# A change to a kernel

A Trainium2 kernel in Tile. Each change is traced through the code before it is run; then its result is given, and at the end why.

## The inputs

From the reference program:

~~~python
D_MODEL = 1024
BATCH = 1
SEQ = 512
DEPTH = 1
DEC_BATCH = 8
DEC_SEQ = 4
PAST_LEN = 1024
PAGE_SIZE = 128
HEAD_DIM = 64
NSA_HEADS = 8
NSA_KV_HEADS = 2
NSA_GROUP = NSA_HEADS // NSA_KV_HEADS
CMP_LEN = 32
CMP_STRIDE = 16
CMP_RATIO = CMP_LEN // CMP_STRIDE
CMP_HIDDEN = 64
SLC_BLOCK = 64
SLC_RATIO = SLC_BLOCK // CMP_STRIDE
N_SELECT = 16
WINDOW = 512
Q_BLOCK = 128
N_KV_SLOTS = 6
GLA_HEADS = 4
GLA_DK = 64
GLA_DV = 128
GLA_LOWRANK = 16
GLA_NORMALIZER = 16.0
GLA_CHUNK = 32
N_BUCKETS = 32
MAX_DISTANCE = 128
D_FF = ((8 * D_MODEL + 767) // 768) * 256
D_PLE = 256
EPS = 1e-6
NEG_INF = -1e30
FORCED_SCORE = 1e9
NSA_Q_DIM = NSA_HEADS * HEAD_DIM
NSA_KV_DIM = N_KV_SLOTS * NSA_KV_HEADS * HEAD_DIM
NSA_GATE_DIM = 3 * NSA_HEADS
GLA_QK_DIM = GLA_HEADS * GLA_DK
GLA_V_DIM = GLA_HEADS * GLA_DV
MIX_WIDTH = NSA_Q_DIM + GLA_V_DIM
IN_SPLITS = (NSA_Q_DIM, NSA_KV_DIM, NSA_GATE_DIM, GLA_QK_DIM, GLA_QK_DIM, GLA_V_DIM, GLA_LOWRANK, GLA_V_DIM)
IN_DIM = sum(IN_SPLITS)
~~~

The reference program's inputs, by name, type and shape:

~~~text
x_prompt: float32 [1, 512, 1024]
x_sample: float32 [8, 4, 1024]
cache_nsa_kv: float32 [1, 80, 128, 4, 2, 64]
cache_win_kv: float32 [1, 8, 512, 2, 2, 64]
state_gla: float32 [1, 8, 4, 64, 128]
page_table: int32 [8, 8]
p_prompt: float32 [1, 1, 512, 256]
p_sample: float32 [1, 8, 4, 256]
norm_mix: float32 [1, 1024]
w_in: float32 [1, 1024, 2856]
cmp_pe: float32 [1, 2, 32, 64]
cmp_w1: float32 [1, 2, 2048, 64]
cmp_w2: float32 [1, 2, 64, 64]
w_gk: float32 [1, 16, 256]
b_gk: float32 [1, 256]
gla_norm: float32 [1, 128]
w_o: float32 [1, 1024, 1024]
norm_ffn: float32 [1, 1024]
w_gate: float32 [1, 1024, 2816]
w_up: float32 [1, 1024, 2816]
w_down: float32 [1, 2816, 1024]
w_ple: float32 [1, 256, 1024]
norm_ple: float32 [1, 1024]
w_ple_gate: float32 [1, 1024, 1024]
rel_bias: float32 [32, 8]
norm_final: float32 [1024]
~~~

## The kernel

This version passes the check below. Parts that the changes do not touch are left out, as marked.

~~~python
from contextlib import ExitStack, nullcontext
import numpy as np
import concourse.bass as bass
import concourse.tile as tile
from concourse import mybir
from concourse._compat import with_exitstack
F32 = mybir.dt.float32
F32R = mybir.dt.float32r
I32 = mybir.dt.int32
AF = mybir.ActivationFunctionType
ALU = mybir.AluOpType
AX = mybir.AxisListType
D = 1024
SEQ = 512
NB = 8
# ... lines 16 to 22 stand in the diff
EPS = 1e-6
BIG = 1e30
FM_GLA = ("qg0", "qg1", "kg0", "kg1", "gg0", "gg1", "gg2", "gg3", "gl")
FM_NSA = ("kc", "vc", "ks", "kw", "q0", "q1", "q2", "q3")
FM = FM_GLA + FM_NSA
@with_exitstack
def kernel_body(ctx: ExitStack, tc: tile.TileContext, i: dict, o: dict):
    nc = tc.nc
    PE, ACT, DVE, POOL, SP = nc.tensor, nc.scalar, nc.vector, nc.gpsimd, nc.sync
    PSUM = bass.MemoryType.PSUM
    def pool(name, bufs=1, space=None, stack=ctx, side=None):
        kw = {"reuse_waits": "tile"}
        if space is not None:
            kw["space"] = space
        if side is not None:
            kw["side"] = side
        return stack.enter_context(tc.tile_pool(name=name, bufs=bufs, **kw))
    cst = pool("cst")
    wp = pool("wp")
    drp = pool("drp", space=bass.MemoryType.DRAM)
    psp = pool("psp", bufs=2, space=PSUM)
    pe, sp = [None], [None]
    def mm(out, lhsT, rhs, start=True, stop=True):
        pe[0] = PE.matmul(out, lhsT, rhs, start=start, stop=stop)
    def proj_ps(name="pj"):
        return psp.tile([128, 512], F32, name=name, tag="pj")
    def load_x(t, hf):
        c0, c1 = HALF[hf]
        for k in range(0, KT, 4):
            SP.dma_start(t[:, k:k + 4, c0:c1], i["xT"][:, k:k + 4, c0:c1])
    def const(name, shape, dtype=F32, src=None):
        t = cst.tile(list(shape), dtype, name="c_" + name)
        SP.dma_start(t, i[name] if src is None else src)
# ... lines 56 to 60 left out
    gcols = cst.tile([128, 4, KT], F32, name="gcols")
# ... lines 62 to 65 left out
    def gather_page(dst, n, src):
        POOL.indirect_dma_start(out=dst, out_offset=None, in_=src.rearrange("a p c -> (a p) c"),
                                in_offset=bass.IndirectOffsetOnAxis(ap=pidx[:, n:n + 1], axis=0))
    def load_page(dst, n, src):
        def go():
            v = SP.value_load(pt[0:1, n:n + 1], min_val=0, max_val=src.shape[0] - 1)
            return SP.dma_start(dst, src[bass.ds(v, 1)].rearrange("a p c -> p (a c)"))
        if len(issued) < 4:
            issued.append(go())
        else:
            with tc.issue_after(issued[-4].ins):
                issued.append(go())
    third, count = [], [0, 0]
    def fetch(src, n):
        own, b = (third[0], 1) if third and count[1] % 3 == 0 else (wp, 2)
        raw = own.tile([128, 1024], F32, name="wraw", bufs=b)
        count[1] += 1
        sp[0] = SP.dma_start(raw[:, :n], src)
        return raw
    def load_w(src, n, lo=None, dst=None, raw=None):
        raw = fetch(src, n) if raw is None else raw
        if dst is None:
            count[0] += 1
# ... lines 89 to 95 stand in the diff
            DVE.tensor_sub(wl[:, :n], raw[:, :n], wh[:, :n])
        return wh, wl
    def acc3(ps, n, w, wk, xh, xl, xk, hf, start, stop):
        c0, c1 = HALF[hf]
        wh, wl = w
        s = slice(wk * 128, (wk + 1) * 128)
        mm(ps[:, :n], wh[:, s], xh[:, xk, c0:c1], start=start, stop=False)
        mm(ps[:, :n], wh[:, s], xl[:, xk, c0:c1], start=False, stop=False)
        mm(ps[:, :n], wl[:, s], xh[:, xk, c0:c1], start=False, stop=stop)
    def proj(src, nk, xh, xl, hf, w):
        c0, c1 = HALF[hf]
        ps = proj_ps()
        for k in range(nk):
            acc3(ps, c1 - c0, w, k, xh, xl, k, hf, k == 0, k == nk - 1)
# ... lines 110 to 140 left out
    def norm_split(scr, h, bc, hf, g, xh, xl):
        c0, c1 = HALF[hf]
        n = c1 - c0
        r = scr.tile([128, 288], F32, name="nrs", bufs=2)
        ACT.copy(r[:, :n], bc[:, :n])
        for k in range(KT):
            t = scr.tile([128, 288], F32, name="xn", bufs=3)
            gk = gcols[:, g, k:k + 1]
            last = (POOL if k % 2 else DVE).tensor_tensor(t[:, :n], h[:, k, c0:c1], r[:, :n], op=ALU.mult)
            ACT.activation(xh[:, k, c0:c1], t[:, :n], AF.Copy, scale=gk)
            dve = DVE.scalar_tensor_tensor(xl[:, k, c0:c1], t[:, :n], gk, xh[:, k, c0:c1], op0=ALU.mult, op1=ALU.subtract)
# ... lines 152 to 155 left out
    op_ = pool("op", stack=nsa)
    qF = op_.tile([128, NB, 32], F32, name="qF")
    POOL.memset(qF, 0.0)
    KTl = op_.tile([128, NB, 72], F32, name="KTl")
    VT = op_.tile([72, NB, 128], F32, name="VT")
    VCH = op_.tile([32, 2, 2, 64], F32R, name="VCH")
    GT = op_.tile([128, 4, 24], F32, name="GT")
    gate = [op_.tile([128, 4], F32, name=f"gate{z}") for z in range(2)]
# ... lines 164 to 169 stand in the diff
    VHL = ak.tile([128, 4, 4, 2, 64], F32R, name="VHL")
    bia = ak.tile([128, 2496], F32, name="bia")
    band = bia[:, 0:2048].rearrange("p (h c) -> p h c", h=8)
    cb = bia[:, 2048:2496].rearrange("p (h c) -> p h c", h=8)
    rowv = ak.tile([128, 1], F32, name="rowv")
    psa = pool("psa", space=PSUM, stack=att_)
    def g1(name="g1"):
        return psa.tile([128, 512], F32, name=name, tag="sc", bufs=SC)
    xpool = ctx.enter_context(ExitStack())
    xp = pool("xp", stack=xpool, side="right")
    inp = ctx.enter_context(ExitStack())
    xh = xp.tile([128, KT, TT], F32R, name="xh")
    xl = xp.tile([128, KT, TT], F32R, name="xl")
    gx = pool("gx", stack=inp, side="right")
    xt = gx.tile([128, KT * TT], F32, name="x", tag="x")
    x = xt.rearrange("p (k t) -> p k t", k=KT)
    cpool = ctx.enter_context(ExitStack())
    cp = pool("cp", stack=cpool, side="right")
    first = ctx.enter_context(ExitStack())
    np_ = pool("np", stack=first)
    tp_ = pool("tp", stack=first)
# ... lines 191 to 194 left out
    ident = const("ident", (128, 128))
    r_vc = fetch(i["win_fm"][FM.index("vc")], 1024)
    for hf in range(2):
        c0, c1 = HALF[hf]
# ... lines 199 to 218 left out
    SP.dma_start(r31, i["rel"][31:32, :].to_broadcast([128, 8]))
# ... lines 220 to 222 left out
    DVE.tensor_scalar(rel, rel, relm[:, 0:1], relm[:, 1:2], op0=ALU.mult, op1=ALU.add)
# ... lines 224 to 230 left out
    for z in range(3):
        ps = g1("tps")
        mm(ps[0:8, 0:480], rel[0:32, :], ohp[:, 480 * z:480 * z + 480])
        DVE.tensor_copy(tab[:, 480 * z:480 * z + 480], ps[0:8, 0:480])
    tabd = drp.tile([8, 1440], F32, name="tabd")
    w1 = cp.tile([128, 2, 8, 128], F32, name="w1")
    SP.dma_start(w1, i["w1"])
    w2 = cp.tile([128, 64], F32, name="w2")
    SP.dma_start(w2, i["w2"])
    cpv = cp.tile([128, 2, 8, 66], F32, name="cpv")
    SP.dma_start(cpv[:, :, :, 64:66], i["pe"])
    hA = cp.tile([128, NB * 128 + 64], F32, name="hA")
    peb = cp.tile([128, 1], F32, name="peb")
    xc = gx.tile([128, KT * TT], F32, name="xc", tag="x")
    def page_block(b):
# ... lines 246 to 252 stand in the diff
        pg = pages[b]
        for s in range(2):
            ps = g1("cps")
            with tc.issue_after(pe[0].ins):
                for k in range(8):
                    c = s * 128 + k * 16
                    mm(ps[:, :128], w1[:, s, k, :], pg[:, :, c:c + 16], start=k == 0, stop=k == 7)
            tmp = cp.tile([64, 2, 64], F32, name="ctmp", bufs=2)
# ... lines 261 to 263 left out
            ACT.copy(tmp.rearrange("p g (j n) -> p g j n", n=8), pv[64:128])
            ACT.copy(dst.rearrange("p g (j n) -> p g j n", n=8), pv[0:64])
            DVE.tensor_add(dst[:, :, 0:63], dst[:, :, 0:63], tmp[:, :, 1:64])
        if b + 2 < NB:
            pages.append(page_block(b + 2))
    def gelu2(ct, y, h):
        DVE.tensor_scalar_add(h, h, peb[:, 0:1])
        ACT.activation(ct, h, AF.Square)
        DVE.tensor_scalar(ct, ct, 0.044715, 1.0, op0=ALU.mult, op1=ALU.add)
        DVE.tensor_mul(ct, ct, h)
        ACT.activation(ct, ct, AF.Tanh, scale=float(np.sqrt(2.0 / np.pi)))
        DVE.scalar_tensor_tensor(y, ct, 1.0, h, op0=ALU.add, op1=ALU.mult)
    def compress_prompt():
        h = hA[:, 1024:1088]
        for s in range(2):
            ps = g1("cps")
# ... lines 280 to 295 left out
        for g in range(2):
            src = kpp[64 * g:64 * g + 64, 0:32]
# ... lines 298 to 302 left out
        for g in range(2):
            src = vpp[32 * g:32 * g + 32, 0:64]
# ... lines 305 to 321 left out
    def fm_tile(name, evac, w=None, lo=None, then=None):
        w = w or load_w(i["win_fm"][FM.index(name)], 1024, lo)
        for hf in range(2):
            c0, c1 = HALF[hf]
            evac(proj(None, KT, xh, xl, hf, w), hf, c0, c1, c1 - c0)
            if then:
                then(hf)
    def tm_group(gi, evac, lo=None, then=None):
        w = [load_w(i["win_tm"][gi, kk], 1024, lo) for kk in range(2)]
        for t in range(5):
            c0 = 128 * t if t < 4 else TT - 128
            ps = proj_ps()
            for k in range(KT):
                wh, wl = w[k // 4]
                s = slice((k % 4) * 256, (k % 4) * 256 + 256)
                x0, x1 = xh[:, k, c0:c0 + 128], xl[:, k, c0:c0 + 128]
                mm(ps[:, :256], x0, wh[:, s], start=k == 0, stop=False)
                mm(ps[:, :256], x0, wl[:, s], start=False, stop=False)
                mm(ps[:, :256], x1, wh[:, s], start=False, stop=k == KT - 1)
            evac(ps, t)
            if then:
                then(t)
    def ev_c(s):
        raw = cp.tile([128, TT], F32, name="kraw", bufs=2)
# ... lines 346 to 355 left out
    def ev_k(br):
        raw = cp.tile([128, TT], F32, name="kraw", bufs=2)
        def f(ps, hf, c0, c1, n):
            ACT.copy(raw[:, c0:c1], ps[:, :n])
            a = 32 + 512 * br + 256 * hf
            for g in range(2):
                src = ps[64 * g:64 * g + 64, :256]
# ... lines 363 to 371 left out
    def ev_q(r):
        def f(ps, hf, c0, c1, n):
            for g in range(2):
                src = ps[64 * g:64 * g + 64, :256]
                hi = Q[g][64 * g:64 * g + 64, r, 256 * hf:256 * hf + 256]
                lo = Q[g][64 - 64 * g:128 - 64 * g, r, 256 * hf:256 * hf + 256]
# ... lines 378 to 384 left out
    def ev_v(ps, t):
        raw = cp.tile([128, 256], F32, name="vraw", bufs=2)
        if t < 4:
            ACT.copy(raw, ps[:, :256])
            ACT.dma_start(o["kv_tm"][128 * t:128 * t + 128], raw)
            pv = ps[:, :256].rearrange("p (a d) -> p a d", a=4)
            ACT.copy(VHL[:, t, :, 0, :], pv)
            DVE.tensor_sub(VHL[:, t, :, 1, :], pv, VHL[:, t, :, 0, :])
        else:
            ACT.copy(raw[0:32], ps[96:128, :256])
            ACT.dma_start(o["kv_tm"][SEQ:], raw[0:32])
            ACT.dma_start(vnew, raw[0:32])
# ... lines 397 to 399 left out
    def ev_gl(ps, hf, c0, c1, n):
        ACT.copy(glr[32:48, c0:c1], ps[32:48, :n])
        ACT.activation(glr[0:24, c0:c1], ps[0:24, :n], AF.Tanh, scale=0.5)
    def gates():
        sel = cp.tile([24, 12], F32, name="sel")
        SP.dma_start(sel, i["sel"])
        ps = g1("gps")
        for q in range(4):
            PE.transpose(ps[:, 24 * q:24 * q + 24], glr[0:24, 128 * q:128 * q + 128], ident[0:24, 0:24])
        DVE.tensor_scalar(GT.rearrange("p a b -> p (a b)"), ps[:, 0:96], 0.5, 0.5, op0=ALU.mult, op1=ALU.add)
        sgS = cp.tile([24, NS], F32, name="sgS")
        DVE.tensor_scalar(sgS, glr[0:24, SEQ:], 0.5, 0.5, op0=ALU.mult, op1=ALU.add)
        for bg in range(2):
            gs = cp.tile([24, 4, 8, 4], F32, name="gs", bufs=2)
            DVE.tensor_mul(gs, sgS[:, 16 * bg:16 * bg + 16].rearrange("p (b t) -> p b t", t=4)[:, :, None, :].to_broadcast([24, 4, 8, 4]),
                           sel[:, 0:8][:, None, :, None].to_broadcast([24, 4, 8, 4]))
# ... lines 416 to 421 stand in the diff
    block(0)
    fm_tile("ks", ev_k(0))
    flip = tp_.tile([128, 128], F32, name="flip")
    SP.dma_start(flip, i["flip"])
    SP.dma_start(rowv, i["rowv"])
    rv = tp_.tile([128, 2496], F32, name="rv")
# ... lines 428 to 432 left out
    for z in range(5):
        ps = g1("fps")
        c0, c1 = 512 * z, min(512 * z + 512, 2496)
        mm(ps[:, :c1 - c0], flip, rv[:, c0:c1])
        ACT.copy(bia[:, c0:c1], ps[:, :c1 - c0])
    relS = tp_.tile([128, 4, 32], F32, name="relS")
    DVE.tensor_mul(relS[:, 0, :].rearrange("p (h t) -> p h t", t=4), rel[:, :, None].to_broadcast([128, 8, 4]),
                   dlt[:, None, :].to_broadcast([128, 8, 4]))
    DVE.tensor_copy(relS[:, 1:4, :], relS[:, 0:1, :].to_broadcast([128, 3, 32]))
    biasT = tp_.tile([128, 712], F32, name="biasT")
    for a, b in ((0, 512), (512, 712)):
        ps = g1("bps")
        mm(ps[:, 0:b - a], relS.rearrange("p a b -> p (a b)"), ohs[:, a:b])
        ACT.copy(biasT[:, a:b], ps[:, 0:b - a])
    SP.dma_start(biasd, biasT)
    block(1)
    compress_prompt()
    first.close()
    aq = pool("aq", stack=att_)
# ... lines 452 to 463 stand in the diff
    gv = pool("gv", stack=inp, side="right")
    vg = gv.tile([128, 5, 512], F32, name="vg")
    gin = gx.tile([128, KT * TT], F32, name="gin", tag="x")
    qg = gin[:, 0:2 * TT].rearrange("p (a t) -> p a t", a=2)
    kg = gin[:, 2 * TT:4 * TT].rearrange("p (a t) -> p a t", a=2)
    om_n = gin[:, 4 * TT:].rearrange("p (a t) -> p a t", a=4)
    sq_ = pool("sq", stack=inp, side="right")
    pp_ = pool("pp", stack=att_, side="right")
    def ev_scaled(dst, idx, scale):
        def f(ps, hf, c0, c1, n):
            ACT.activation(dst[:, idx, c0:c1], ps[:, :n], AF.Copy, scale=scale)
        return f
    def ev_vg(gi):
        def f(ps, t):
            cs = slice((gi - 1) * 256, gi * 256)
            if t < 4:
                ACT.copy(vg[:, t, cs], ps[:, :256])
            else:
                ACT.copy(vg[0:32, 4, cs], ps[96:128, :256])
        return f
    def ttr(out, in0, in1, init, acc):
        DVE.tensor_tensor_reduce(out=out, in0=in0, in1=in1, scale=1.0, scalar=init, op0=ALU.add, op1=ALU.min, accum_out=acc)
    def unit(qb, g):
        n1 = 128 * (qb + 1)
        nn = min(256, n1)
        nf = n1 - nn
        mn = pp_.tile([128, 4, 8], F32, name="mnp", bufs=2)
        sm = pp_.tile([128, 4, 3, 2], F32, name="smp", bufs=2)
        sc = pp_.tile([128, 4, 3], F32, name="scp", bufs=2)
        POOL.memset(sm, 0.0)
        Ps = []
        def qk(ps, r, a, n):
# ... lines 496 to 506 stand in the diff
            Z = g1("sc")
            for r in range(4):
                qk(Z[:, 32 * r:32 * r + 32], r, 0, 32)
            for r in range(4):
                first(r, Z[:, 32 * r:32 * r + 32])
        for r in range(4):
            hd = 4 * g + r
            P, Pv = Ps[r]
            X = g1("sc")
            if qb == 0:
# ... lines 517 to 521 left out
                S2 = X[:, 32:160], X[:, 160:288]
            else:
                Y = g1("sc")
                if qb == 3:
                    qk(X, r, 32, 512)
                    S2 = X, Y
                else:
                    qk(X[:, :32 + n1], r, 0, 32 + n1)
                    first(r, X[:, 0:32])
                    S2 = X[:, 32:32 + n1], Y[:, :n1]
                qk(Y[:, :n1], r, 544, n1)
            m = mn[:, r, :]
# ... lines 534 to 546 stand in the diff
        DVE.tensor_mul(sc, sc, GT[:, qb, :].rearrange("p (b h r) -> p h r b", b=3, h=2)[:, g])
# ... lines 548 to 557 stand in the diff
            tp = psa.tile([128, 512], F32, name="pT", tag="pT", bufs=PT)
            w = 32 if kt is None else 128
# ... lines 560 to 566 stand in the diff
            DVE.tensor_sub(pl[0:w], tp[0:w], ph[0:w])
            if kt is None:
                vst = VCH[:, g, :, :].rearrange("p a d -> p (a d)")
            else:
# ... lines 571 to 576 stand in the diff
        DVE.tensor_add(om_n[gs_, :, 128 * qb:128 * qb + 128], O[0:64].rearrange("p (r c) -> p r c", r=4),
                       tmp[gs_].rearrange("p (r c) -> p r c", r=4))
    biasS = pp_.tile([128, 712], F32, name="biasS")
    SP.dma_start(biasS, biasd)
    Gm = pp_.tile([128, 128], F32, name="Gm")
    SP.dma_start(Gm, i["Gm"])
    kc = pp_.tile([128, 14], F32, name="kc")
    SP.dma_start(kc, i["kc"])
    SG = []
    def ss(name):
        return psa.tile([128, 512], F32, name=name, tag="ss", bufs=1)
    def s_head(bg):
        P = sq_.tile([128, 1608], F32, name="Ps", bufs=2)
        mn = sq_.tile([128, 8], F32, name="mns", bufs=2)
        sm = sq_.tile([128, 16], F32, name="sms", bufs=2)
        ps = ss("stail")
        for b4 in range(4):
            mm(ps[32 * b4:32 * b4 + 32, 0:72], qF[:, 4 * bg + b4, :], KTl[:, 4 * bg + b4, :])
        DVE.tensor_tensor_reduce(out=P[:, 1536:1600], in0=ps[:, 0:64], in1=biasS[:, 640:704], scale=1.0, scalar=3e38,
                                 op0=ALU.add, op1=ALU.min, accum_out=mn[:, 0:1])
        DVE.tensor_add(P[:, 1600:1608], ps[:, 64:72], biasS[:, 704:712])
        DVE.tensor_reduce(mn[:, 1:3], P[:, 1600:1608].rearrange("p (b t) -> p b t", b=2), axis=AX.X, op=ALU.min)
        pc = P[:, 1536:1600]
        ACT.activation(pc, pc, AF.Exp, bias=mn[:, 0:1], scale=-1.0, accum_out=sm[:, 0:1])
        DVE.reciprocal(sm[:, 1:2], sm[:, 0:1])
        DVE.tensor_scalar_mul(pc, pc, sm[:, 1:2])
        ps = ss("simp")
# ... lines 604 to 618 left out
    def s_chunk(bg, c):
        P, pc, pen, mn, sm = SG[bg]
        ps = ss("sS")
        for b4 in range(4):
            b = 4 * bg + b4
            kt = pp_.tile([128, 512], F32, name="kch", bufs=2)
# ... lines 625 to 638 left out
        elif c == 1:
            DVE.tensor_add(P[:, 896:1024], ps[:, 384:512], biasS[:, 0:128])
            DVE.tensor_tensor_reduce(out=P[:, 512:896].rearrange("p (k c) -> p k c", c=64),
                                     in0=ps[:, 0:384].rearrange("p (k c) -> p k c", c=64),
                                     in1=pen[:, 8:14, None].to_broadcast([128, 6, 64]), scale=1.0,
                                     scalar=mn[:, 3:4], op0=ALU.add, op1=ALU.min, accum_out=mn[:, 7:8])
            pv = P[:, 896:1024].rearrange("p (k c) -> p k c", c=64)
            DVE.tensor_tensor_reduce(out=pv, in0=pv, in1=pen[:, 14:16, None].to_broadcast([128, 2, 64]), scale=1.0,
                                     scalar=mn[:, 7:8], op0=ALU.add, op1=ALU.min, accum_out=mn[:, 4:5])
        else:
            DVE.tensor_tensor_reduce(out=P[:, 1024:1536], in0=ps, in1=biasS[:, 128:640], scale=1.0,
                                     scalar=mn[:, 2:3], op0=ALU.add, op1=ALU.min, accum_out=mn[:, 5:6])
    def s_weights(bg):
        P, pc, pen, mn, sm = SG[bg]
        pieces = ((0, 1024, 1), (1024, 1536, 2), (1600, 1604, 1), (1604, 1608, 2))
        for z, (a, b, br) in enumerate(pieces):
            ACT.activation(P[:, a:b], P[:, a:b], AF.Exp, bias=mn[:, 3 + br:4 + br], scale=-1.0, accum_out=sm[:, 2 + z:3 + z])
# ... lines 656 to 659 left out
        for a, b, br in pieces:
            DVE.tensor_scalar_mul(P[:, a:b], P[:, a:b], sm[:, 11 + br:12 + br])
    def s_scores():
        for bg in range(2):
            s_head(bg)
            for c in range(3):
                yield from s_chunk(bg, c)
            s_weights(bg)
    scores = s_scores()
    def tick(*_):
        next(scores, None)
# ... lines 671 to 691 stand in the diff
    att_.close()
    psu = pool("psu", space=PSUM, stack=inp)
    psg = pool("psg", space=PSUM, stack=inp)
    def g1(name="g1"):
        return psg.tile([128, 512], F32, name=name, tag="g1", bufs=2)
    gz = pool("gz", stack=inp, side="right")
    om_g = gz.tile([128, 4, TT], F32, name="om_g")
    sp_ = pool("sp", stack=inp, side="right")
    gp = pool("gp", stack=nsa)
    def ev_silu(idx):
        def f(ps, hf, c0, c1, n):
            t = gz.tile([128, 288], F32, name="sth", bufs=2)
            ACT.activation(t[:, :n], ps[:, :n], AF.Tanh, scale=0.5)
            DVE.scalar_tensor_tensor(om_g[:, idx, c0:c1], t[:, :n], 1.0, ps[:, :n], op0=ALU.add, op1=ALU.mult)
        return f
    def s_values():
        for bg in range(2):
            P = SG[bg][0]
            O = psg.tile([128, 512], F32, name="sO", tag="sO", bufs=1)
            for kg_ in range(4):
                n = min(4, 13 - 4 * kg_)
                tp = proj_ps("sT")
                pT = sp_.tile([128, 512], F32, name="pT", bufs=2)
                for j in range(n):
                    kt = 4 * kg_ + j
                    w = 128 if kt < 12 else 72
                    PE.transpose(tp[0:w, 128 * j:128 * j + 128], P[:, 128 * kt:128 * kt + w], ident)
                if n == 4:
                    (ACT.copy if kg_ % 2 else DVE.tensor_copy)(pT, tp)
                else:
                    DVE.tensor_copy(pT[0:72, 0:128], tp[0:72, 0:128])
                for j in range(n):
                    kt = 4 * kg_ + j
                    w = 128
                    if kt < 8:
                        vt = sp_.tile([128, 4, 128], F32, name="vch", bufs=4)
                        for b4 in range(4):
                            m = 8 * (4 * bg + b4) + kt
                            if b4:
                                load_page(vt[:, b4, :], m, i["pgv"])
                            else:
                                gather_page(vt[:, b4, :], m, i["pgv"])
                    elif kt < 12:
                        vt = sp_.tile([128, 4, 128], F32, name="vch", bufs=4)
                        SP.dma_start(vt, i["winv"][bg, kt - 8])
                    else:
                        vt, w = VT[:, 4 * bg:4 * bg + 4, :], 72
                    with tc.issue_after(pe[0].ins):
                        for b4 in range(4):
                            c = 128 * j + 32 * b4
                            mm(O[32 * b4:32 * b4 + 32, 0:128], pT[0:w, c:c + 32], vt[0:w, b4, :], start=kt == 0, stop=kt == 12)
                    yield
            Os = sp_.tile([128, 128], F32, name="Os", bufs=2)
            ACT.copy(Os, O[:, 0:128])
            tp = g1("sOT")
            PE.transpose(tp[:, 0:128], Os, ident)
            for g in range(2):
                DVE.tensor_copy(om_n[64 * g:64 * g + 64, :, SEQ + 16 * bg:SEQ + 16 * bg + 16].rearrange("p r (b t) -> p b r t", t=4),
                                tp[64 * g:64 * g + 64, 0:128].rearrange("p (b h r t) -> p b h r t", b=4, h=2, r=4)[:, :, g])
# ... lines 751 to 758 stand in the diff
    SP.dma_start(tri4, i["tri4"])
    bmask = gp.tile([128, 8], F32, name="bmask")
    SP.dma_start(bmask, i["bmask"])
    glan = gp.tile([128, 1], F32, name="glan")
    SP.dma_start(glan, i["glan"])
# ... lines 764 to 781 stand in the diff
    kds = gp.tile([128, 2, NS], F32, name="kds")
    Es = gp.tile([128, 2, NS], F32, name="Es")
    POOL.memset(qm, 0.0)
    for ip in range(2):
        cs = slice(ip * 128, ip * 128 + 128)
        sps = g1("sps")
        mm(sps[:, 0:32], ls[0:32, 4, cs], tri4[:, 0, :])
        mm(sps[:, 32:64], ls[0:32, 4, cs], tri4[:, 1, :])
        Ens = gp.tile([128, 2, NS], F32, name="Ens", bufs=1)
        ACT.activation(Es[:, ip, :], sps[:, 0:32], AF.Exp)
        ACT.activation(Ens[:, 0, :], sps[:, 0:32], AF.Exp, scale=-1.0)
        ACT.activation(Ens[:, 1, :], sps[:, 32:64], AF.Exp)
        DVE.tensor_mul(qs[:, ip, :], qg[:, ip, SEQ:], Es[:, ip, :])
        DVE.tensor_mul(ksm[:, ip, :], kg[:, ip, SEQ:], Ens[:, 0, :])
        DVE.tensor_mul(kds[:, ip, :], kg[:, ip, SEQ:], Ens[:, 1, :])
        POOL.tensor_copy(qm[:, ip, :].rearrange("p (b c) -> p b c", c=36)[:, :, 0:4],
                         qs[:, ip, :].rearrange("p (b t) -> p b t", t=4))
    atm = gp.tile([32, 4, 32], F32, name="atm")
    for hh in range(2):
        hp = slice(64 * hh, 64 * hh + 64)
        attps = g1("attps")
        for ip in range(2):
            mm(attps[0:32, ip * 32:ip * 32 + 32], ksm[hp, ip, :], qs[hp, ip, :])
        DVE.tensor_mul(atm[:, hh::2, :], attps[0:32, 0:64].rearrange("p (h c) -> p h c", h=2),
                       tri4[:, 2:3, :].to_broadcast([32, 2, 32]))
    kdTp = g1("kdTp")
    kdT = gp.tile([32, 4, 64], F32, name="kdT")
    for ip in range(2):
        PE.transpose(kdTp[0:32, ip * 128:ip * 128 + 128], kds[:, ip, :], ident)
    DVE.tensor_copy(kdT.rearrange("p a b -> p (a b)"), kdTp[0:32, 0:256])
    vs3 = gp.tile([96, 512], F32R, name="vs3")
    kd3 = gp.tile([96, 4, 128], F32R, name="kd3")
    POOL.memset(kd3.bitcast(F32), 0.0)
    v4 = vg[0:32, 4, :]
    ACT.copy(vs3[0:32], v4)
    ACT.copy(vs3[64:96], v4)
    DVE.tensor_sub(vs3[32:64], v4, vs3[0:32])
    for hd in range(4):
        cs = slice(64 * (hd % 2), 64 * (hd % 2) + 64)
        ACT.copy(kd3[0:32, hd, cs], kdT[:, hd, :])
        ACT.copy(kd3[32:64, hd, cs], kdT[:, hd, :])
        DVE.tensor_sub(kd3[64:96, hd, cs], kdT[:, hd, :], kd3[0:32, hd, cs])
    oi = gp.tile([128, 128], F32, name="oi")
    ois = gp.tile([128, 128], F32, name="ois")
    oiq = psg.tile([128, 512], F32, name="oiq", tag="go", bufs=1)
    for ip in range(2):
        s01 = gp.tile([128, 17, 128], F32, name="s01", tag="S", bufs=2)
        s0, s1 = s01[:, 0:NB], s01[:, NB:2 * NB]
        SP.dma_start(s0, i["s0"][:, ip])
        for hh in range(2):
            hd = 2 * ip + hh
            hp = slice(64 * hh, 64 * hh + 64)
            for b in range(NB):
                mm(oiq[32 * hd:32 * hd + 32, 0:128], qm[hp, ip, 32 * b:32 * b + 32], s0[hp, b, :], start=b == 0, stop=b == NB - 1)
        for z in range(2):
            U = psu.tile([128, 512], F32, name="U", tag="U", bufs=2)
# ... lines 838 to 844 stand in the diff
                DVE.scalar_tensor_tensor(s1[:, b, :], s0[:, b, :], Es[:, ip, 4 * b + 3:4 * b + 4],
                                         U[:, (b % 4) * 128:(b % 4) * 128 + 128], op0=ALU.mult, op1=ALU.add)
        SP.dma_start(o["st_s"][:, ip], s1)
        tick()
    oip = g1("oip")
    for hd in range(4):
        mm(oip[32 * hd:32 * hd + 32, 0:128], atm[:, hd, :], vg[0:32, 4, hd * 128:hd * 128 + 128])
    ACT.copy(ois, oiq[:, 0:128])
    DVE.tensor_add(oi, oip[:, 0:128], ois)
    sst = gp.tile([128, 4], F32, name="sst")
    ACT.activation(ois, oi, AF.Square, accum_out=sst[:, 0:1])
    DVE.tensor_scalar(sst[:, 1:2], sst[:, 0:1], 1.0 / 128, EPS, op0=ALU.mult, op1=ALU.add)
    POOL.tensor_tensor(sst[:, 2:3], sst[:, 1:2], mhalf[:, 0:1], op=ALU.pow)
    DVE.tensor_scalar_mul(oi, oi, sst[:, 2:3])
    oit = g1("oit")
# ... lines 860 to 865 stand in the diff
        cs = slice(ip * 128, ip * 128 + 128)
        bps, rps = g1("bps"), g1("rps")
        for t in range(4):
            mm(bps[:, t * 128:t * 128 + 128], ls[:, t, cs], tri[:, 0, :])
        E = gp.tile([128, SEQ], F32, name="E", bufs=2)
        En = gp.tile([128, SEQ], F32, name="En", bufs=2)
        X = gp.tile([128, SEQ], F32, name="X", bufs=2)
        ACT.activation(E, bps, AF.Exp)
        ACT.activation(En, bps, AF.Exp, scale=-1.0)
        for t in range(4):
            mm(rps[:, t * 128:t * 128 + 128], ls[:, t, cs], tri[:, 1, :])
        ACT.activation(X, rps, AF.Exp)
        DVE.tensor_mul(En, kg[:, ip, :SEQ], En)
        DVE.tensor_mul(X, kg[:, ip, :SEQ], X)
        qe = gp.tile([128, SEQ], F32, name="qe", bufs=2)
        DVE.tensor_mul(qe, qg[:, ip, :SEQ], E)
        kdp = g1("kdp")
        for t in range(4):
            PE.transpose(kdp[:, t * 128:t * 128 + 128], X[:, t * 128:t * 128 + 128], ident)
        S = gp.tile([128, 17, 128], F32, name="S", bufs=2)
        POOL.memset(S[:, 0, :], 0.0)
        kv = kdp.rearrange("p (t c) -> p t c", t=4)
        for c in range(4):
            cp_ = slice(32 * c, 32 * c + 32)
            (ACT.copy if c % 2 else DVE.tensor_copy)(kdz[cp_, :, c, :], kv[cp_])
        tick()
        for t in range(4):
            U = psu.tile([128, 512], F32, name="U", tag="U", bufs=2)
            for c in range(4):
                for hh in range(2):
                    hd = 2 * ip + hh
                    mm(U[64 * hh:64 * hh + 64, 128 * c:128 * c + 128], kdz[:, t, c, 64 * hh:64 * hh + 64],
                       vg[:, t, hd * 128:hd * 128 + 128])
# ... lines 899 to 908 stand in the diff
            attp = g1("att")
            for t in range(4):
                ts = slice(128 * t, 128 * t + 128)
                mm(attp[:, ts], En[hp, ts], qe[hp, ts])
            att = gp.tile([128, 4, 128], F32, name="atts", bufs=2)
            DVE.tensor_mul(att, attp.rearrange("p (t c) -> p t c", t=4),
                           tri[:, 2:3, :].to_broadcast([128, 4, 128]))
            atts.append(att)
        tick()
        for hh in range(2):
            hd = 2 * ip + hh
            hp = slice(64 * hh, 64 * hh + 64)
            SP.dma_start(o["st_p"][hd], S[hp, 16, :])
            op = psu.tile([128, 512], F32, name="U", tag="U", bufs=2) if hh else psg.tile([128, 512], F32, name="go", tag="go", bufs=1)
            for t in range(4):
                ts = slice(128 * t, 128 * t + 128)
                mm(op[:, ts], atts[hh][:, t, :], vg[:, t, hd * 128:hd * 128 + 128], start=True, stop=False)
                for c in range(4):
# ... lines 927 to 932 stand in the diff
            og = gp.tile([128, 4, 128], F32, name="og", bufs=2)
            so = gp.tile([128, 4, 128], F32, name="so", bufs=1)
            st = gp.tile([128, 12], F32, name="gst", bufs=2)
            ACT.activation(so, op.rearrange("p (t c) -> p t c", t=4), AF.Square)
            DVE.tensor_reduce(st[:, 0:4], so, axis=AX.X, op=ALU.add)
            DVE.tensor_scalar(st[:, 4:8], st[:, 0:4], 1.0 / 128, EPS, op0=ALU.mult, op1=ALU.add)
            POOL.tensor_tensor(st[:, 8:12], st[:, 4:8], mhalf, op=ALU.pow)
            DVE.tensor_mul(og, op.rearrange("p (t c) -> p t c", t=4),
                           st[:, 8:12][:, :, None].to_broadcast([128, 4, 128]))
            tick()
            ogp = g1("ogp")
            with tc.issue_after(pe[0].ins):
                for t in range(4):
                    PE.transpose(ogp[:, t * 128:t * 128 + 128], og[:, t, :], ident)
            DVE.scalar_tensor_tensor(om_g[:, hd, 0:SEQ], ogp, glah[:, 0:1], om_g[:, hd, 0:SEQ],
                                     op0=ALU.mult, op1=ALU.mult)
# ... lines 949 to 961 stand in the diff
    h = hp_.tile([128, KT, TT], F32, name="h")
    xh = hp_.tile([128, KT, TT], F32R, name="xh3", tag="xh")
    xl = hp_.tile([128, KT, TT], F32R, name="xl3", tag="xl")
    third.append(pool("wx"))
    count[0] = count[1] = 0
    fp = pool("fp")
    psf = pool("psf", space=PSUM)
    res = ctx.enter_context(ExitStack())
    wr = pool("wr", stack=res, side="right")
    def pk(name="pk"):
        return psf.tile([128, 512], F32, name=name, tag="pk", bufs=4)
    def nm(name):
        return psf.tile([128, 512], F32, name=name, tag="nm", bufs=2)
    def residual(mt, hf, ps, acc):
        c0, c1 = HALF[hf]
        n = c1 - c0
        DVE.tensor_add(h[:, mt, c0:c1], h[:, mt, c0:c1], ps[:, :n])
        sq_add(fp, acc[hf], h[:, mt, c0:c1], mt == 0)
    def new_acc():
        return [fp.tile([128, 288], F32, name="acc2", bufs=4) for _ in range(2)]
    def stats(hf):
        return rstd(fp, nm, [acc[hf]], hf)
    def norm(dg, hf, g):
        norm_split(fp, h, bcast(nm, dg, hf), hf, g, xh, xl)
    def resident(src, n, mt, tag):
        dst = [wr.tile([128, n], F32R, name=f"{tag}{z}{mt}") for z in "hl"]
        return load_w(src, n, POOL if mt % 2 else None, dst)
    acc = new_acc()
    w = w_wo
    own = {mt: [wr.tile([128, 1024], F32R, name=f"wo{z}{mt}") for z in "hl"] for mt in (7, 6, 5, 2, 3, 4)}
    load_x(h, 0)
    w += [load_w(i["wo"][mt], 1024, POOL if mt % 2 else None, own[mt]) for mt in range(2, KT)]
    load_x(h, 1)
    dg = [None, None]
# ... lines 996 to 1003 stand in the diff
                with tc.issue_after(pe[0].ins):
                    norm(dg[0], 0, 1)
        dg[hf] = stats(hf)
    res.close()
    xpool.close()
    hid = ctx.enter_context(ExitStack())
    hd_ = pool("hd", stack=hid, side="right")
    hh = hd_.tile([128, NFF, TT], F32R, name="hh")
    hl = hd_.tile([128, NFF, TT], F32R, name="hl")
    for mt in range(NFF):
        wg = load_w(i["wg"][mt], 1024)
        wu = load_w(i["wu"][mt], 1024)
        if 2 <= mt < 18:
            with tc.issue_after(sp[0].ins):
                if mt < 10:
                    SP.dma_start(o["wk"][mt - 2], i["wink"][mt - 2])
                else:
                    z = mt - 10
                    SP.dma_start(o["wv"][z // 4, z % 4], i["winv"][z // 4, z % 4])
        for hf in range(2):
            c0, c1 = HALF[hf]
            n = c1 - c0
            pg, pu = pk("pg"), pk("pu")
            for ps, w in ((pg, wg), (pu, wu)):
                for k in range(KT):
                    acc3(ps, n, w, k, xh, xl, k, hf, k == 0, k == KT - 1)
                if mt == 0 and hf == 0 and w is wg:
# ... lines 1031 to 1041 left out
    for mt in range(KT):
# ... lines 1043 to 1082 left out
    def finish(dg, hf):
        c0, c1 = HALF[hf]
# ... lines 1085 to 1088 left out
        for k in range(0, KT, 2):
            y = pl_.tile([128, 2, 288], F32, name="y", bufs=4)
            for j in range(2):
                src, gk = h[:, k + j, c0:c1], gcols[:, 3, k + j:k + j + 1]
# ... lines 1093 to 1098 left out
    for hf in (1, 0):
        c0, c1 = HALF[hf]
        n = c1 - c0
        for mt in range(KT):
            pg, pp = pk("pg"), pk("pp")
# ... lines 1104 to 1129 left out
def _bucket(n):
    n = np.maximum(n, 0)
    nf = np.maximum(n, 1).astype(np.float32)
# ... lines 1133 to 1141 left out
    same = j // 32 == i // 32
    c["tri"] = np.stack([(same & (j <= i)) / 16.0, (same & (j > i)) / 16.0, same & (j <= i)], 1).astype(f)
    j, i = j[:32], i[:, :32]
    same = j // 4 == i // 4
# ... lines 1146 to 1172 left out
def _layout(z):
# ... lines 1174 to 1185 left out
    gl = np.zeros((D, 128), f)
# ... lines 1187 to 1244 left out
~~~

## The check

Each version is built for the chip and then run in the instruction-level simulator with its race detector on. The run must end, and the outputs must be finite and agree with the reference within bounds. A version can fail by a data race, a semaphore race, a deadlock, NaN or inf, wrong values, a read of memory that it has not written, or a refusal by the build. The simulator fills memory that was never written with NaN and refuses most reads of bytes that still belong to an earlier tile. Tile gives a tile its slot at its first write; tiles of one tag take their slots in the order in which the code first writes them, while other ready work may be reordered; a deadlock over slots is found when the kernel is built.

## Change 1, to the kernel above

~~~diff
--- before.py
+++ after.py
@@ -16,7 +16,7 @@
 NT = 4
 NS = NB * NT
 TT = SEQ + NS
-WRAW, PT, SC = 2, 2, 2
+PT, SC, NP = 2, 2, 6
 HALF = ((0, 256), (256, TT))
 KT = D // 128
 NFF = 22
@@ -89,7 +89,10 @@
             own, b = (third[0], 1) if third and count[0] % 3 == 0 else (wp, 2)
             dst = [own.tile([128, 1024], F32R, name=name, bufs=b) for name in ("wh", "wl")]
         wh, wl = dst
-        ACT.copy(wh[:, :n], raw[:, :n])
+        if lo is POOL:
+            POOL.tensor_scalar(wh[:, :n], raw[:, :n], 1.0, 0.0, op0=ALU.mult, op1=ALU.add)
+        else:
+            ACT.copy(wh[:, :n], raw[:, :n])
         if lo is POOL:
             POOL.tensor_tensor(wl[:, :n], raw[:, :n], wh[:, :n], op=ALU.subtract)
         else:
@@ -164,6 +167,7 @@
     glr = op_.tile([64, TT], F32, name="glr")
     vnew = drp.tile([NS, 256], F32, name="vnew")
     biasd = drp.tile([128, 712], F32, name="biasd")
+    lsd = drp.tile([128, 5, 256], F32, name="lsd")
     att_ = ctx.enter_context(ExitStack())
     ak = pool("ak", stack=att_)
     KD = [[ak.tile([128, 1056], F32R, name=f"KD{z}{g}") for g in range(2)] for z in range(2)]
@@ -246,7 +250,10 @@
         pg = xc[:, 2048 * (b % 2):2048 * (b % 2) + 2048].rearrange("p (j c) -> p j c", j=8)
         with tc.issue_after(last.ins):
             for j in range(8):
-                gather_page(pg[:, j, :], b * 8 + j, i["pgc"])
+                if j % 2:
+                    load_page(pg[:, j, :], b * 8 + j, i["pgc"])
+                else:
+                    gather_page(pg[:, j, :], b * 8 + j, i["pgc"])
         return pg
     pages = [page_block(b) for b in range(2)]
     def block(b):
@@ -416,6 +423,23 @@
             ps = g1("gsp")
             mm(ps[:, 0:4], gs.rearrange("p b h t -> p (b h t)"), sel[:, 8:12])
             DVE.tensor_copy(gate[bg], ps[:, 0:4])
+    def decays():
+        wgk = cp.tile([64, 256], F32, name="wgk")
+        SP.dma_start(wgk[32:49, :], i["wgk"])
+        ls = cp.tile([128, 5, 256], F32, name="ls")
+        zm = cp.tile([128, 5, 256], F32, name="zm")
+        POOL.memset(ls[:, 4, :], 0.0)
+        POOL.memset(zm[:, 4, :], 0.0)
+        for t in range(5):
+            n = 128 if t < 4 else 32
+            ps = g1("zps")
+            mm(ps[:n, :256], glr[32:49, 128 * t:128 * t + n], wgk[32:49, :])
+            ACT.activation(ls[:n, t, :], ps[:n, :256], AF.Abs)
+            ACT.activation(ls[:n, t, :], ls[:n, t, :], AF.Exp, scale=-1.0)
+            DVE.tensor_scalar(zm[:n, t, :], ps[:n, :256], 0.0, None, op0=ALU.min)
+        ACT.activation(ls, ls, AF.Ln, bias=1.0)
+        DVE.tensor_sub(ls, zm, ls)
+        ACT.dma_start(lsd, ls)
     fm_tile("kc", ev_c(0), w_kc)
     fm_tile("vc", ev_c(1), load_w(None, 1024, raw=r_vc))
     SP.dma_start(tabd, tab)
@@ -452,12 +476,13 @@
     Q = [aq.tile([128, 4, SEQ], F32R, name=f"Q{g}") for g in range(2)]
     fm_tile("kw", ev_k(1))
     block(2)
+    fm_tile("gl", ev_gl)
+    decays()
     tm_group(0, ev_v, then=lambda t: block({1: 3, 3: 4}[t]) if t in (1, 3) else None)
     for r in range(3):
         fm_tile(f"q{r}", ev_q(r))
         block(5 + r)
     fm_tile("q3", ev_q(3))
-    fm_tile("gl", ev_gl)
     gates()
     compress_pages()
     cpool.close()
@@ -496,11 +521,9 @@
             for z in range(2):
                 mm(ps, Q[g][:, r, 128 * qb:128 * qb + 128], KD[z][g][:, a:a + n], start=z == 0, stop=z == 1)
         for r in range(4):
-            if qb > 1 or r % 2 == 0:
-                Pt = pp_.tile([128, 1088], F32, name="Pp", bufs=5)
-            off = 0 if qb > 1 else (32 + 2 * n1) * (r % 2)
-            P = Pt[:, off:off + 32 + 2 * n1]
-            Ps.append((P, P[:, 32:32 + 2 * n1].rearrange("p (b c) -> p b c", b=2)))
+            P = pp_.tile([128, 544], F32, name="Pp", bufs=NP)
+            P1 = P[:, 32 + n1:32 + 2 * n1] if qb < 2 else pp_.tile([128, 512], F32, name="Pq", bufs=5)[:, 0:n1]
+            Ps.append((P, (P[:, 32:32 + n1], P1)))
         def first(r, C):
             ttr(Ps[r][0][:, 0:32], C, cb[:, 4 * g + r, 24 - 8 * qb:56 - 8 * qb], 3e38, mn[:, r, 0:1])
         if qb == 3:
@@ -534,13 +557,13 @@
             for b in range(2):
                 if nf:
                     DVE.tensor_reduce(m[:, 3 + b:4 + b], S2[b][:, :nf], axis=AX.X, op=ALU.min)
-                ttr(Pv[:, b, nf:], S2[b][:, nf:], band[:, hd, 256 - nn:], m[:, 3 + b:4 + b] if nf else 3e38, m[:, 1 + b:2 + b])
+                ttr(Pv[b][:, nf:], S2[b][:, nf:], band[:, hd, 256 - nn:], m[:, 3 + b:4 + b] if nf else 3e38, m[:, 1 + b:2 + b])
             ACT.activation(P[:, 0:32], P[:, 0:32], AF.Exp, bias=m[:, 0:1], scale=-1.0, accum_out=sm[:, r, 0, 0:1])
             for b in range(2):
                 if nf:
-                    ACT.activation(Pv[:, b, :nf], S2[b][:, :nf], AF.Exp, bias=m[:, 1 + b:2 + b], scale=-1.0,
+                    ACT.activation(Pv[b][:, :nf], S2[b][:, :nf], AF.Exp, bias=m[:, 1 + b:2 + b], scale=-1.0,
                                    accum_out=sm[:, r, 1 + b, 0:1])
-                ACT.activation(Pv[:, b, nf:], Pv[:, b, nf:], AF.Exp, bias=m[:, 1 + b:2 + b], scale=-1.0,
+                ACT.activation(Pv[b][:, nf:], Pv[b][:, nf:], AF.Exp, bias=m[:, 1 + b:2 + b], scale=-1.0,
                                accum_out=sm[:, r, 1 + b, 1:2])
         DVE.tensor_reduce(sc, sm, axis=AX.X, op=ALU.add)
         DVE.reciprocal(sc, sc)
@@ -548,10 +571,12 @@
         if qb == 0:
             DVE.tensor_scalar_mul(sc[:, :, 0], sc[:, :, 0], rowv[:, 0:1])
         for r in range(4):
-            P, Pv = Ps[r]
+            P = Ps[r][0]
             DVE.tensor_scalar_mul(P[:, 0:32], P[:, 0:32], sc[:, r, 0:1])
-            DVE.tensor_scalar_mul(Pv[:, 0], Pv[:, 0], sc[:, r, 1:2])
-            POOL.tensor_scalar(Pv[:, 1], Pv[:, 1], sc[:, r, 2:3], 1.0, op0=ALU.mult, op1=ALU.mult)
+        for r in range(4):
+            Pv = Ps[r][1]
+            DVE.tensor_scalar_mul(Pv[0], Pv[0], sc[:, r, 1:2])
+            POOL.tensor_scalar(Pv[1], Pv[1], sc[:, r, 2:3], 1.0, op0=ALU.mult, op1=ALU.mult)
         O = psa.tile([128, 512], F32, name="pO", tag="pO", bufs=1)
         blocks = [(None, None)] + [(kt, b) for b in range(2) for kt in range(qb + 1)]
         for z, (kt, b) in enumerate(blocks):
@@ -560,7 +585,7 @@
             for r in range(4):
                 P, Pv = Ps[r]
                 PE.transpose(tp[0:w, 128 * r:128 * r + 128],
-                             P[:, 0:32] if kt is None else Pv[:, b, 128 * kt:128 * kt + 128], ident)
+                             P[:, 0:32] if kt is None else Pv[b][:, 128 * kt:128 * kt + 128], ident)
             ph = pp_.tile([128, 512], F32R, name="ph", bufs=3)
             pl = pp_.tile([128, 512], F32R, name="pl", bufs=3)
             ACT.copy(ph[0:w], tp[0:w])
@@ -571,6 +596,8 @@
                 vst = VHL[:, kt, 2 * b + g, :, :].rearrange("p a d -> p (a d)")
             mm(O, vst, ph[0:w], start=z == 0, stop=False)
             mm(O, vst, pl[0:w], start=False, stop=z == len(blocks) - 1)
+            if z % 4 == 2:
+                tick()
         tmp = pp_.tile([128, 512], F32, name="pOt", bufs=1)
         gs_ = slice(64 * g, 64 * g + 64)
         ACT.copy(tmp[gs_], O[64:128])
@@ -671,21 +698,19 @@
     tick()
     unit(3, 0)
     fm_tile("kg0", ev_scaled(kg, 0, 1.0), lo=POOL, then=tick)
+    unit(3, 1)
     unit(0, 0)
-    unit(3, 1)
+    unit(0, 1)
     fm_tile("kg1", ev_scaled(kg, 1, 1.0), lo=POOL, then=tick)
-    unit(0, 1)
     unit(2, 0)
     fm_tile("qg0", ev_scaled(qg, 0, 0.125), lo=POOL, then=tick)
+    tm_group(1, ev_vg(1), lo=POOL, then=tick)
+    tick()
+    unit(1, 0)
     fm_tile("qg1", ev_scaled(qg, 1, 0.125), lo=POOL, then=tick)
-    unit(1, 0)
-    tm_group(1, ev_vg(1), lo=POOL, then=tick)
     unit(2, 1)
     unit(1, 1)
     tm_group(2, ev_vg(2), lo=POOL, then=tick)
-    tick()
-    tick()
-    tick()
     tick()
     for _ in scores:
         pass
@@ -751,8 +776,6 @@
     values = s_values()
     def tick(*_):
         next(values, None)
-    wgk = gp.tile([64, 256], F32, name="wgk")
-    SP.dma_start(wgk[32:49, :], i["wgk"])
     tri = gp.tile([128, 3, 128], F32, name="tri")
     SP.dma_start(tri, i["tri"])
     tri4 = gp.tile([32, 3, 32], F32, name="tri4")
@@ -764,18 +787,7 @@
     glah = gp.tile([128, 1], F32, name="glah")
     DVE.tensor_scalar_mul(glah, glan, 0.5)
     ls = gp.tile([128, 5, 256], F32, name="ls")
-    POOL.memset(ls[:, 4, :], 0.0)
-    zm = gp.tile([128, 5, 256], F32, name="zm", tag="S", bufs=2)
-    for t in range(5):
-        n = 128 if t < 4 else 32
-        ps = g1("zps")
-        mm(ps[:n, :256], glr[32:49, 128 * t:128 * t + n], wgk[32:49, :])
-        ACT.activation(ls[:n, t, :], ps[:n, :256], AF.Abs)
-        ACT.activation(ls[:n, t, :], ls[:n, t, :], AF.Exp, scale=-1.0)
-        DVE.tensor_scalar(zm[:n, t, :], ps[:n, :256], 0.0, None, op0=ALU.min)
-    ACT.activation(ls, ls, AF.Ln, bias=1.0)
-    for a, b, n in ((0, 4, 128), (4, 5, 32)):
-        DVE.tensor_sub(ls[:n, a:b, :], zm[:n, a:b, :], ls[:n, a:b, :])
+    SP.dma_start(ls, lsd)
     qs = gp.tile([128, 2, NS], F32, name="qs")
     qm = gp.tile([128, 2, 36 * NB], F32, name="qm")
     ksm = gp.tile([128, 2, NS], F32, name="ksm")
@@ -838,7 +850,7 @@
             for hh in range(2):
                 hd = 2 * ip + hh
                 vb = gp.tile([96, 4, 128], F32R, name="vb", tag="atts", bufs=2)
-                POOL.tensor_tensor(vb, vs3[:, hd * 128:hd * 128 + 128][:, None, :].to_broadcast([96, 4, 128]),
+                DVE.tensor_tensor(vb, vs3[:, hd * 128:hd * 128 + 128][:, None, :].to_broadcast([96, 4, 128]),
                                    bmask[0:96, 4 * z:4 * z + 4][:, :, None].to_broadcast([96, 4, 128]), op=ALU.mult)
                 mm(U, kd3[:, hd, :], vb.rearrange("p b d -> p (b d)"), start=hh == 0, stop=hh == 1)
             for b in range(4 * z, 4 * z + 4):
@@ -860,6 +872,11 @@
     PE.transpose(oit[:, 0:128], oi, ident)
     og_s = gp.tile([128, 128], F32, name="og_s")
     ACT.activation(og_s, oit[:, 0:128], AF.Copy, scale=glah[:, 0:1])
+    def split_o(k, hf):
+        c0, c1 = HALF[hf]
+        src = om_n[:, k, c0:c1] if k < 4 else om_g[:, k - 4, c0:c1]
+        ACT.copy(xh2[:, k, c0:c1], src)
+        DVE.tensor_sub(xl2[:, k, c0:c1], src, xh2[:, k, c0:c1])
     kdz = gp.tile([128, 4, 4, 128], F32, name="kdz")
     POOL.memset(kdz, 0.0)
     for ip in range(2):
@@ -899,10 +916,15 @@
             for c in range(4 * t, 4 * t + 4):
                 DVE.scalar_tensor_tensor(S[:, c + 1, :], S[:, c, :], E[:, 32 * c + 31:32 * c + 32],
                                          U[:, (c % 4) * 128:(c % 4) * 128 + 128], op0=ALU.mult, op1=ALU.add)
+            tick()
         for j in range(2):
             fm_tile(f"gg{2 * ip + j}", ev_silu(2 * ip + j), lo=POOL, then=tick)
         if ip:
+            xh2 = xp.tile([128, KT, TT], F32R, name="xh2", tag="xh")
+            xl2 = xp.tile([128, KT, TT], F32R, name="xl2", tag="xl")
             w_wo = [load_w(i["wo"][mt], 1024) for mt in range(2)]
+            for k in range(6):
+                split_o(k, 0)
         atts, ops = [], []
         for hh in range(2):
             hp = slice(64 * hh, 64 * hh + 64)
@@ -927,6 +949,11 @@
                     mm(op[32 * c:32 * c + 32, ts], qe[hp, 128 * t + 32 * c:128 * t + 32 * c + 32],
                        S[hp, 4 * t + c, :], start=False, stop=True)
             ops.append(op)
+        if ip:
+            part = [proj_ps("pk") for _ in w_wo]
+            for ps, w in zip(part, w_wo):
+                for k in range(6):
+                    acc3(ps, HALF[0][1], w, k, xh2, xl2, k, 0, k == 0, False)
         for hh in range(2):
             hd = 2 * ip + hh
             op = ops[hh]
@@ -949,13 +976,10 @@
     for _ in values:
         pass
     DVE.tensor_mul(om_g[:, :, SEQ:], om_g[:, :, SEQ:], og_s.rearrange("p (h t) -> p h t", h=4))
-    xh2 = xp.tile([128, KT, TT], F32R, name="xh2", tag="xh")
-    xl2 = xp.tile([128, KT, TT], F32R, name="xl2", tag="xl")
-    for c0, c1 in HALF:
-        for k in range(KT):
-            src = om_n[:, k, c0:c1] if k < 4 else om_g[:, k - 4, c0:c1]
-            ACT.copy(xh2[:, k, c0:c1], src)
-            DVE.tensor_sub(xl2[:, k, c0:c1], src, xh2[:, k, c0:c1])
+    for k in (6, 7):
+        split_o(k, 0)
+    for k in range(KT):
+        split_o(k, 1)
     nsa.close()
     inp.close()
     hp_ = pool("hp")
@@ -996,8 +1020,8 @@
     for hf in range(2):
         for mt in range(KT):
             c0, c1 = HALF[hf]
-            ps = pk()
-            for k in range(KT):
+            ps, done = (part[mt], 6) if mt + hf * KT < 2 else (pk(), 0)
+            for k in range(done, KT):
                 acc3(ps, c1 - c0, w[mt], k, xh2, xl2, k, hf, k == 0, k == KT - 1)
             residual(mt, hf, ps, acc)
             if hf and mt == 0:
~~~

### Trace

1. The hunks, in order.
 - Constants: `WRAW` goes, `NP = 6` arrives.
 - `load_w`: for `lo is POOL`, `wh` is written by POOL instead of ACT.
 - `lsd`, a DRAM tile [128, 5, 256].
 - `page_block`: odd `j` uses `load_page` (SP) into `xc`.
 - `decays()`: new cp tiles `wgk`, `ls`, `zm`; PSUM tag sc; writes `lsd`. `gl` moves earlier.
 - `unit`: `Pp` becomes [128, 544] with 6 buffers, `Pq` [128, 512] with 5; `Pv` becomes a pair; a `tick()` in the block loop; the scaling loops split.
 - The order of units and projections changes; three ticks go.
 - The late decay block goes; `ls` is loaded from `lsd`.
 - `vb` moves from POOL to DVE.
 - `split_o`; `xh2`/`xl2` allocated inside `ip == 1`; a `tick()` per `t`.
 - `part`: two `proj_ps("pk")` tiles (tag pj) hold partial sums of wo; the residual loop finishes them.

2. `POOL.tensor_scalar(wh[:, :n], raw[:, :n], 1.0, 0.0, ...)`: both operands are SBUF tiles, so the rule that GpSimd has no PSUM port is kept. `wh` is still the rounded value and `wl` the remainder of that same `wh`. Closed.

3. `page_block`: is the `load_page` destination the same shape as the gather's? `pg[:, j, :]` is [128, 256], and `src[bass.ds(v, 1)].rearrange("a p c -> p (a c)")` gives one page as [128, c]. Half `b % 2` of `xc` ends at 4096 of 8 × 544 = 4352 columns. `issue_after(last.ins)` binds only instructions on the engine of `last`; the SP loads wait through the tile dependencies on `xc`. The definitions of `pt` and `issued` are left out; both names are already used by `load_page`. Closed.

4. `decays()`: who writes what `ls` reads? For t = 0..3 all 128 rows are written. For t = 4 rows 0..31 are written, and `POOL.memset(ls[:, 4, :], 0.0)` and the same for `zm` cover rows 32..127. Ln of 0 + 1 is 0 there, so the full-tile subtraction is finite. `glr[32:48]` comes from `ev_gl`, now traced just before. Row 48 is written in lines left out, if at all before this point, so nothing is claimed for it. `ACT.dma_start(lsd, ls)` precedes `SP.dma_start(ls, lsd)` through one DRAM tile that Tile tracks. No fault shown.

5. `unit`, sizes. qb = 0: 32 + 2·128 = 288. qb = 1: 32 + 512 = 544, exactly the width of `P`. qb = 2: `P` uses 416 and `Pq` 384. qb = 3: 544 and 512. For qb ≥ 2 the first `nf` columns come from the Exp on `S2` and the rest from `ttr`, so every column is written. Four `Pp` of a unit fit in six slots; the next unit's third tile waits on the previous unit's transposes, which stand earlier in the code. Bytes: 5 × 4352 = 21760 before, 6 × 2176 + 5 × 2048 = 23296 after, small growth. Closed.

6. `tick()` inside the block loop: could it disturb the open group in `pO`? `s_chunk` writes tag ss, another bank; the bits that `first_mm` clears belong to one 2 KiB bank (the Trainium skill's PSUM page). Banks: pj 2, sc 2, pT 2, pO 1, ss 1 = 8. `for _ in scores` drains the rest. `tick` is rebound only after the last unit. Closed.

7. `vb` on DVE: SBUF inputs `vs3` and `bmask` both start at partition 0, so they share a quadrant. Closed.

8. `split_o(k, 0)` for k in 0..5: k < 4 reads `om_n[:, k, 0:256]`, filled by the units. k = 4, 5 read `om_g` heads 0, 1, finished in the `ip = 0` pass. `xh2` reuses tag xh after the last gg projection of `ip = 1`. Closed.

9. `part = [proj_ps("pk") for _ in w_wo]`. `w_wo` has two entries and `psp` is `bufs=2`, so `part` takes both pj slots. They are released only after `residual(mt, hf, ps, acc)` for mt = 0 and 1, hf = 0. Does anything between the two ask for a pj tile? After `part` stand two ticks (one per `hh`) and `for _ in values: pass`; `s_values` contains `tp = proj_ps("sT")`. The question is whether all its `sT` tiles are taken before `part`.

10. Counting the generator. Each `bg` has kg_ = 0..3 with n = 4, 4, 4, 1, one `yield` per `j`, so 13 yields per `bg`. `sT` is allocated in calls 1, 5, 9, 13 for bg = 0 and in calls 14, 18, 22, 26 for bg = 1. The last `sT` belongs to call 26.

11. Counting ticks before `part`.
 - The decode loop over `ip` with `o["st_s"]`: 2.
 - Prefill `ip = 0`: 1 after `kdz`, 4 from the new per-`t` tick, 2 × 2 from the gg tiles, 1 after `atts`, 2 in the output `hh` loop = 12, running total 14.
 - Prefill `ip = 1` up to `part`: 1 + 4 + 4 + 1 = 10, running total 24.
 So calls 25 and 26 fall after `part`. Call 25 is kg_ = 2, j = 3 and takes no pj tile. Call 26, at `hh = 1`, takes the last `sT`.

12. Can that `sT` get a slot? Tiles of one tag are first written in code order: `part[0]`, `part[1]`, then `sT`. `sT` therefore needs one of the two slots back, from `part[0]` or `part[1]`. For either, the remaining matmuls, k = 6, 7, need `om_g` heads 2, 3 for columns 0:256, which do not come from `s_values`, so reordering could let them run. The release still needs the DVE add in `residual`: `h[:, mt, c0:c1]` plus `ps`.

13. Does that add wait on `s_values`? `h` is the first tile of `hp_`, opened after `nsa.close()`. `op_` is a left-side pool of `nsa` and starts with `qF` 1024 bytes, `KTl` 2304, `VT` 4096, so `VT` spans bytes 3328 to 7424 of `op_`. `h` is 8 × 544 × 4 = 17408 bytes, so if `hp_` starts where `op_` did it covers `VT`. Lines 152 to 155 are left out, so that base is inferred from the stack order. `VT` is read by call 26 itself: kt = 12 takes `vt, w = VT[:, 4 * bg:4 * bg + 4, :], 72`, and its matmul needs `pT`, copied from that same `sT`.

14. The cycle: `sT` waits for `part[0]` or `part[1]`; each of them waits for its add into `h`; `h` waits for `VT` to be released; `VT` waits for the last matmul of `s_values`; that matmul waits for `sT`. No engine reordering breaks it, since every edge is a slot or a data dependency.

15. Remaining places. `done = 6` resumes with `start` false and stops at k = 7, the right group. `psf` takes 4 + 2 banks beside pj's 2, total 8.

16. Weighing: no wrong value, space overrun or unwritten read was shown. The slot cycle on pj is met on every schedule, because 24 ticks come before `part` and the last `sT` needs the 26th. The forecast is a deadlock over slots, found when the kernel is built. The one inferred link is where `hp_` begins.

Verdict before the run: it deadlocks (chance of passing: 5 in 100).

### Result

The version deadlocked.

~~~text
DeadlockException: Deadlock detected!
Tile wraw_6082 (needed by I-6083, InstDMACopy from kernel.py::83) is waiting for a slot of tag 'wraw' (without tag= or offset=, a tile's tag is its name) of pool 'wp' (bufs=2); all of that tag's slots are held by wraw_6070, wraw_6074.
Tile sT_5982 (needed by I-5984, InstMatmult from kernel.py::743) is waiting for a slot of tag 'pj' of pool 'psp' (bufs=2); all of that tag's slots are held by pk_5916, pk_5917.
If the tiles on a line above must be live at the same time, raise bufs= for their tag or give some of them another tag.
  line 1265, in kernel: with tile.TileContext(nc) as tc:
~~~

## Trying a fix

Steps 9 to 14 found this cycle: `sT_5982` is call 26's tile; `pk_5916` and `pk_5917` are `part`, filling pj. `wraw_6082` likely queues behind the same stall, through `wr`. The last calls of `s_values` must stand before `part`, which keeps the early sums.

~~~diff
--- before.py
+++ after.py
@@ -951,4 +951,6 @@
             ops.append(op)
         if ip:
+            for _ in values:
+                pass
             part = [proj_ps("pk") for _ in w_wo]
             for ps, w in zip(part, w_wo):
~~~

Calls 25 and 26 and the tail of `s_values` now precede `part`, so no pj tile is requested while it is held. The tail takes one g1 tile, after both `att` tiles, and writes `om_n` from column 512, outside the columns 0:256 already split. No tile is added. The remaining risk is a second fault behind this one, in the `wraw` line or in moved code the build had not yet checked. Chance of passing: 83 in 100.

The patched version passed the check.

The run confirms that nothing still waits for a slot, the `wraw` line included; its path through `wr` stays a guess, and the patched version was not run on a chip. The patch cures the fault. It gives up the interleaving of the last calls with the closing `hh` loop. The "must" is too strong: opening only one of the two sums early would leave a pj slot for that `sT`. A new tag would need a free bank, and pj 2, U 2, g1 2, sO 1 and go 1 already fill all eight. "from column 512" is false: this tail starts at 528.

## Why change 1 failed

A tile keeps its slot until its last reader is done, and tiles of one tag are first written in code order. Open sums that hold every slot of a shared tag must therefore not wait for later work that needs one of those slots. The check's description gives the order. Before the change the `wo` sums began only after `for _ in values`, in a pool of their own, and each projection's `pj` tile was released by its own evacuation.

On a chip. The build stops while the instructions are being ordered, so no program exists and nothing reaches a chip.

The trace in hindsight. The forecast was right. Steps 9 to 11 and the first part of step 12 decided it: two slots, both taken, and a request in call 26 after 24 ticks. Step 12 is false where it says that reordering could let k = 6, 7 run: for k = 7, `om_g` head 3 comes from `ogp` transposes that `tc.issue_after(pe[0].ins)` places behind the last matmul of call 26, which waits for that `sT`. The cycle therefore closes already there, without step 13.

Step 13 rests on a guess about where `hp_` begins; neither the message nor the passing run confirms that link. The trace did not foresee the `wraw` line, which went away with the same patch and so was a companion of this stall. The open doubt about row 48 of `glr` in step 4 is not what stopped the build, and the patched version passed with `decays()` unchanged.

To carry over. When partial sums are opened early in a shared PSUM tag, count the generator's calls still to come: if the sums hold all the tag's slots, one of those calls needs a slot, and the sums are released only by work that waits for that call, the build deadlocks.
